# A change to a kernel

A Trainium2 kernel in raw Bass. Each change is traced through the code before it is run; then its result is given, and at the end why.

## The inputs

From the reference program:

~~~python
D_MODEL = 1024
BATCH = 1
SEQ = 256
DEPTH = 2
GRID_W = 64
CTX_LEN = 256
CHUNK = 64
GLA_HEADS = 4
GLA_DK = 64
GLA_DV = 128
GLA_GATE_RANK = 16
GLA_GATE_TAU = 16.0
ATT_Q_HEADS = 8
ATT_KV_HEADS = 2
ATT_HEAD_DIM = 64
ATT_GROUP = ATT_Q_HEADS // ATT_KV_HEADS
ROPE_AXIS_DIM = ATT_HEAD_DIM // 2
ROPE_THETA = 10000.0
Q_BLOCK = 128
HGRN_HEADS = 8
HGRN_DF = 128
HGRN_DV = D_MODEL // HGRN_HEADS
D_FF = ((8 * D_MODEL + 3 * 256 - 1) // (3 * 256)) * 256
EVEN_SIZES = (GLA_HEADS * GLA_DK, GLA_HEADS * GLA_DK, GLA_HEADS * GLA_DV, GLA_HEADS * GLA_DV, 2 * GLA_GATE_RANK,
              ATT_Q_HEADS * ATT_HEAD_DIM, ATT_KV_HEADS * ATT_HEAD_DIM, ATT_KV_HEADS * ATT_HEAD_DIM)
ODD_SIZES = (HGRN_HEADS * HGRN_DF,) * 3 + (HGRN_HEADS * HGRN_DV,) * 2
EVEN_MIX = GLA_HEADS * GLA_DV + ATT_Q_HEADS * ATT_HEAD_DIM
ODD_MIX = HGRN_HEADS * HGRN_DV
N_EVEN = (DEPTH + 1) // 2
N_ODD = DEPTH // 2
EPS = 1e-6
ADA_CHUNKS = 6
H_A = 8
Q_LORA = 256
KV_LORA = 128
NOPE_DIM = 64
def setup_inputs(seed=0):
    out = dict(first_inputs(seed))
    for name, value in second_inputs(seed + 1).items():
        if name != "x":
            out[name + "_2"] = value
    return out
def setup_inputs(seed=0):
    import zlib
    import numpy as np
    out = dict(_drawn_inputs(seed))
    spreads = {}
    factors = {'norm_post_mix': 3.748,
     'norm_pre_ffn': 3.39,
     'norm_post_ffn': 4.23,
     'gla_b_gate': 8.0,
     'gla_out_norm': 5.585,
     'att_q_norm': 8.0,
     'att_k_norm': 8.0,
     'hgrn_lower_bounds': 8.0,
     'hgrn_out_norm': 6.597,
     'norm1_g_2': 8.0,
     'norm2_g_2': 6.705,
     'mla_q_norm_g_2': 8.0,
     'mla_w_uq_2': 4.082,
     'mla_kv_norm_g_2': 8.0,
     'mla_qn_g_2': 8.0,
     'mla_kn_g_2': 8.0,
     's5_a_re_f_2': 64.0,
     's5_a_im_f_2': 59.496,
     's5_b_re_f_2': 64.0,
     's5_b_im_f_2': 64.0,
     's5_c_re_f_2': 64.0,
     's5_c_im_f_2': 64.0,
     's5_log_dt_f_2': 64.0,
     's5_a_re_b_2': 64.0,
     's5_a_im_b_2': 59.832,
     's5_b_re_b_2': 64.0,
     's5_b_im_b_2': 64.0,
     's5_c_re_b_2': 64.0,
     's5_c_im_b_2': 64.0,
     's5_log_dt_b_2': 64.0}
    for name, (base, spread) in spreads.items():
        noise = np.random.default_rng([zlib.crc32(name.encode()), seed]).standard_normal(out[name].shape)
        drawn = base * np.exp(spread * noise) if base else spread * noise
        out[name] = jnp.asarray(drawn.astype(out[name].dtype))
    for name, factor in factors.items():
        out[name] = (out[name] * factor).astype(out[name].dtype)
    return out
~~~

## The kernel

This version passes the check below. Parts that the changes do not touch are left out, as marked.

~~~python
from contextlib import ExitStack
import math
import numpy as np
import concourse.bass as bass
from concourse import mybir
F32 = mybir.dt.float32
U8 = mybir.dt.uint8
ALU = mybir.AluOpType
ACT = mybir.ActivationFunctionType
AX = mybir.AxisListType
D = 1024
KT = 8
T = 512
TC = 256
FF1 = 2816
FF2 = 4096
EPS = 1e-6
LEVELS = (64, 32, 16, 8, 4, 2, 1)
VEC = {}
def _vec_layout():
    at = 0
    for name, n in (
# ... lines 23 to 34 left out
NVEC = _vec_layout()
CST = {}
def _cst_layout():
    at = 0
    for name, n in (
        ("ident", 128), ("ones", 128), ("bd", 128), ("rotE", 128), ("rotM", 128), ("rotR", 128),
        ("smask", 516), ("distF", 512), ("distR", 512), ("mF", 128), ("mR", 128), ("bd32", 128),
        ("cosE", 256), ("sinE", 256), ("cosM", 256), ("sinM", 256), ("cosR", 256), ("sinR", 256),
    ):
        CST[name] = (at, n)
        at += n
    return at
NCST = _cst_layout()
class Lane:
    def __init__(self, name, sem):
        self.name, self.sem, self.items, self.n, self.held = name, sem, [], 0, []
    def do(self, f, after=(), mark=True, inc=1, sem=None):
        waits = list(after) + self.held
        self.held = []
        if mark:
            self.n += 1
        self.items.append([waits, f, self.sem if mark else None, 1])
        return (self.sem, self.n)
    def dma(self, out, in_, sem, after=()):
        waits = list(after) + self.held
        self.held = []
        self.items.append([waits, lambda e: e.dma_start(out, in_), sem, 16])
    def last(self):
        if self.items and self.items[-1][2] is None:
            self.n += 1
            self.items[-1][2] = self.sem
        return (self.sem, self.n)
# ... lines 67 to 81 left out
class Vec(Lane):
    def tt(self, out, a, b, op, after=()):
        return self.do(lambda e: e.tensor_tensor(out, a, b, op), after)
    def mul(self, out, a, b, after=()):
        return self.tt(out, a, b, ALU.mult, after)
    def add(self, out, a, b, after=()):
        return self.tt(out, a, b, ALU.add, after)
    def sub(self, out, a, b, after=()):
        return self.tt(out, a, b, ALU.subtract, after)
    def ts(self, out, a, s1, op0, s2=None, op1=None, after=()):
        if op1 is None:
            return self.do(lambda e: e.tensor_scalar(out, a, s1, None, op0), after)
        return self.do(lambda e: e.tensor_scalar(out, a, s1, s2, op0, op1), after)
    def stt(self, out, a, s, b, op0, op1, after=()):
        return self.do(lambda e: e.scalar_tensor_tensor(out=out, in0=a, scalar=s, in1=b, op0=op0, op1=op1), after)
    def copy(self, out, a, after=()):
        return self.do(lambda e: e.tensor_copy(out, a), after)
    def zero(self, out, after=()):
        return self.do(lambda e: e.memset(out, 0.0), after)
class Act(Lane):
    def act(self, out, a, func, scale=1.0, bias=0.0, accum=None, after=()):
        if accum is None:
            return self.do(lambda e: e.activation(out, a, func, bias=bias, scale=scale), after)
        return self.do(lambda e: e.activation(out, a, func, bias=bias, scale=scale, accum_out=accum), after)
    def copy(self, out, a, after=()):
        return self.do(lambda e: e.activation(out, a, ACT.Copy), after)
class Pe(Lane):
    def mm(self, out, lhsT, rhs, start, stop, after=(), mark=False):
        return self.do(lambda e: e.matmul(out, lhsT, rhs, start=start, stop=stop, skip_group_check=True), after, mark)
    def tr(self, out, a, ident, after=(), mark=False):
        return self.do(lambda e: e.transpose(out, a, ident), after, mark)
class Ring:
    def __init__(self, sp, slots, sems):
        self.sp, self.slots, self.sems = sp, slots, sems
        self.at, self.count, self.users = 0, [0] * len(slots), [[] for _ in slots]
    def load(self, *parts):
        i = self.at % len(self.slots)
        self.at += 1
        for k, (view, src) in enumerate(parts):
            self.sp.dma(view(self.slots[i]), src, self.sems[i], self.users[i] if k == 0 else ())
            self.count[i] += 16
        return i, (self.sems[i], self.count[i])
    def free(self, i, token):
        self.users[i] = [token]
    def scratch(self):
        i = self.at % len(self.slots)
        self.at += 1
        return i, list(self.users[i])
class Banks:
    def __init__(self, tiles):
        self.tiles, self.readers, self.at = tiles, [[] for _ in tiles], 0
    def take(self, lo=0, hi=8):
        i = lo + (self.at - lo) % (hi - lo)
        self.at = i + 1
        return i
    def free(self, i, *tokens):
        self.readers[i] = list(tokens)
class Program:
    def __init__(self, nc, ctx, io, stop=None):
        self.nc, self.ctx, self.io, self.stop = nc, ctx, io, stop
        sem = lambda n: ctx.enter_context(nc.semaphore(n))
        self.sb = lambda n, shape, dt=F32: ctx.enter_context(nc.sbuf_tensor("sb_" + n, shape, dt))
        self.pe, self.act, self.dve, self.pool, self.sp = (
            Pe("pe", sem("pe_n")), Act("act", sem("act_n")), Vec("dve", sem("dve_n")),
            Vec("pool", sem("pool_n")), Lane("sp", sem("sp_n")))
        self.vec = self.sb("vec", [128, NVEC])
        self.cst = self.sb("cst", [128, NCST])
        self.msk = self.sb("msk", [128, 15, 128], U8)
        self.X = self.sb("X", [128, KT, T])
        self.H = self.sb("H", [128, KT, T])
        self.SX = self.sb("SX", [128, 2, KT, 2])
        self.M = self.sb("M", [128, 48, 2])
        self.CO = self.sb("CO", [128, 4, 2, KT])
        self.RS = self.sb("RS", [128, T])
        self.NW = 22816
        self.R = self.sb("R", [128, self.NW])
        self.slots = [self.sb(f"slot{i}", [128, 4096]) for i in range(4)]
        self.ring = Ring(self.sp, self.slots, [sem(f"ring{i}") for i in range(4)])
        self.ps = [ctx.enter_context(nc.psum_tensor(f"ps{i}", [128, 512], F32)) for i in range(8)]
        self.read = [[] for _ in range(8)]
        self.turn = {}
        self.s_in, self.s_x, self.s_ld, self.s_out = sem("s_in"), sem("s_x"), sem("s_ld"), sem("s_out")
        self.n_ld = 0
        self.at = 0
    def alloc(self, *shape):
        n = int(np.prod(shape))
        assert self.at + n <= self.NW, (self.at, n)
        v = self.R[:, self.at:self.at + n]
        self.at += n
        if len(shape) == 2:
            v = v.rearrange("p (a b) -> p a b", b=shape[1])
        if len(shape) == 3:
            v = v.rearrange("p (a b c) -> p a b c", b=shape[1], c=shape[2])
        if len(shape) == 4:
            v = v.rearrange("p (a b c d) -> p a b c d", b=shape[1], c=shape[2], d=shape[3])
        return v
    def v(self, name, i=0, n=1):
        a, _ = VEC[name]
        return self.vec[:, a + i:a + i + n]
    def c(self, name, n=None, p0=0, p1=128):
        a, w = CST[name]
        return self.cst[p0:p1, a:a + (w if n is None else n)]
    def bank(self, lo=0, hi=8):
        i = lo + self.turn.get((lo, hi), 0) % (hi - lo)
        self.turn[lo, hi] = self.turn.get((lo, hi), 0) + 1
        return i, self.ps[i], list(self.read[i])
    def fence(self):
        lanes = (self.pe, self.act, self.dve, self.pool)
        tokens = [l.last() for l in lanes]
        for l in lanes:
            l.held = l.held + tokens
        self.phase = tokens
        self.read = [[] for _ in range(8)]
        self.at = 0
    def load(self, out, src):
        self.sp.dma(out, src, self.s_ld)
        self.n_ld += 16
        return (self.s_ld, self.n_ld)
    def wslot(self, W, c0, c1, l=None):
        n = c1 - c0
        src = W if l is None else W[l]
        view = lambda s: s[:, 0:KT * n].rearrange("p (k n) -> p k n", k=KT)
        i, tok = self.ring.load((view, src[:, c0:c1].rearrange("(k p) n -> p k n", p=128)))
        return i, view(self.slots[i]), tok
    def begin(self):
        io = self.io
        for out, name in ((self.vec[:, :], "vec"), (self.cst[:, :], "cst"), (self.msk[:, :, :], "msk")):
            self.sp.dma(out, io[name], self.s_in)
        t_in = (self.s_in, 48)
        self.sp.dma(self.X[:, :, :], io["xT"], self.s_x)
        self.t_x = (self.s_x, 16)
        for lane in (self.pe, self.act, self.dve, self.pool):
            lane.held.append(t_in)
        e = self.R[:, 0:32]
        a, _ = VEC["c"]
        src = self.vec[:, a:a + 32]
        t = self.act.act(e, src, ACT.Exp, scale=-1.0)
        t = self.dve.ts(e, e, 1.0, ALU.add, after=[t])
        t = self.dve.do(lambda g: g.reciprocal(self.R[:, 32:64], e), [t])
        src4 = src.rearrange("p (b w k) -> p b w k", b=2, w=2)
        r4 = self.R[:, 32:64].rearrange("p (b w k) -> p b w k", b=2, w=2)
        for b in range(2):
            for w in range(2):
                t = self.dve.mul(self.SX[:, b, :, w], src4[:, b, w, :], r4[:, b, w, :], after=[t])
        self.t_sx = t
        self.epsc = self.v("eps")
        self.act.held.append(self.t_x)
        self.dve.held.append(self.t_x)
    def mods(self, W, bias, blk, l, pre, post, pre2, post2):
        i, ps, rd = self.bank(7, 8)
        for g in range(12):
            s, view, tok = self.wslot(W, 512 * g, 512 * g + 512, l)
            for m in range(4):
                mt = 4 * g + m
                for k in range(KT):
                    tm = self.pe.mm(ps[:, 2 * mt:2 * mt + 2], view[:, k, 128 * m:128 * m + 128],
                                    self.SX[:, blk, k, :], k == 0, k == KT - 1,
                                    after=[tok, self.t_sx] + rd, mark=(k == KT - 1 and m == 3))
            self.ring.free(s, tm)
        P = ps[:, 0:96].rearrange("p (m w) -> p m w", w=2)
        bb = self.v(bias, 48 * l, 48)
        for w in range(2):
            t = self.dve.add(self.M[:, :, w], P[:, :, w], bb, after=[tm])
        self.read[i] = [t]
        for j, (idx, name, one) in enumerate(((1, pre, 1.0), (2, post, 0.0), (4, pre2, 1.0), (5, post2, 0.0))):
            for w in range(2):
                m = self.M[:, 8 * idx:8 * idx + 8, w]
                if name is None:
                    tc = self.dve.copy(self.CO[:, j, w, :], m, after=[t])
                else:
                    tc = self.dve.stt(self.CO[:, j, w, :], m, one, self.v(name, 8 * l, 8), ALU.add, ALU.mult, after=[t])
        self.t_co = tc
    def rstd(self, out, ps_view, n, after, eps=EPS):
        t = self.act.act(out, ps_view, ACT.Ln, scale=1.0 / n, bias=self.epsc[0:out.shape[0], 0:1], after=after)
        return self.act.act(out, out, ACT.Exp, scale=-0.5, after=[t]), t
    def norm_mod(self, n0, j, shift, after=()):
        n = T - n0
        i, ps, rd = self.bank(6, 7)
        for t in range(KT):
            ta = self.act.act(self.H[:, t, n0:T], self.X[:, t, n0:T], ACT.Square, after=after)
            tp = self.pe.mm(ps[:, 0:n], self.c("ones"), self.H[:, t, n0:T], t == 0, t == KT - 1,
                            after=[ta] + rd, mark=(t == KT - 1))
        te, tl = self.rstd(self.RS[:, 0:n], ps[:, 0:n], D, [tp])
        self.read[i] = [tl]
        self.t_h = [None] * KT
        for t in range(KT):
            tv = self.dve.mul(self.H[:, t, n0:T], self.X[:, t, n0:T], self.RS[:, 0:n], after=[te, tp])
            for w, a, b in ((1, 0, TC), (0, TC, T)):
                if b <= n0:
                    continue
                h = self.H[:, t, a:b]
                sc, sh = self.CO[:, j, w, t:t + 1], self.M[:, 8 * shift + t, w:w + 1]
                if t % 2:
                    tt = self.act.act(h, h, ACT.Identity, scale=sc, bias=sh, after=[tv, self.t_co])
                else:
                    tt = self.dve.ts(h, h, sc, ALU.mult, sh, ALU.add, after=[tv, self.t_co])
            self.t_h[t] = tt
    def resid(self, Y, n0, j, norm, after):
        n = T - n0
        if norm:
            i, ps, rd = self.bank(6, 7)
            for t in range(KT):
                ta = self.act.act(self.H[:, t, 0:n], Y[:, t, :], ACT.Square, after=[after[t]])
                tp = self.pe.mm(ps[:, 0:n], self.c("ones"), self.H[:, t, 0:n], t == 0, t == KT - 1,
                                after=[ta] + rd, mark=(t == KT - 1))
            te, tl = self.rstd(self.RS[:, 0:n], ps[:, 0:n], D, [tp])
            self.read[i] = [tl]
        for t in range(KT):
            tv = after[t]
            if norm:
                tv = self.dve.mul(Y[:, t, :], Y[:, t, :], self.RS[:, 0:n], after=[te, after[t]])
            for w, a, b in ((1, 0, TC), (0, TC, T)):
                if b <= n0:
                    continue
                self.dve.stt(self.X[:, t, a:b], Y[:, t, a - n0:b - n0], self.CO[:, j, w, t:t + 1],
                             self.X[:, t, a:b], ALU.mult, ALU.add, after=[tv, self.t_co])
    def fm(self, w, m0, m, n0, out, after, lo=0, hi=4, po=0, eng=None, K=KT, rhs=None, **kw):
        n = T - n0
        i, ps, rd = self.bank(lo, hi)
        for k in range(K):
            r = self.H[:, k, n0:T] if rhs is None else rhs(k)
            h = [self.t_h[k]] if rhs is None else []
            tm = self.pe.mm(ps[po:po + m, 0:n], w[:, k, m0:m0 + m], r, k == 0, k == K - 1,
                            after=list(after) + rd + h, mark=(k == K - 1))
        self.read[i] = [out(ps[po:po + m, 0:n], tm)]
        return tm
    def tm(self, w, c0, c1, jt, out, after, lo=0, hi=4):
        i, ps, rd = self.bank(lo, hi)
        for k in range(KT):
            tk = self.pe.mm(ps[:, 0:c1 - c0], self.H[:, k, 128 * jt:128 * jt + 128], w[:, k, c0:c1],
                            k == 0, k == KT - 1, after=list(after) + rd + [self.t_h[k]], mark=(k == KT - 1))
        self.read[i] = [out(ps[:, 0:c1 - c0], tk)]
        return tk
    def down(self, W, S, n, k_of, kt, after, Y):
        for k0 in range(0, kt, 4):
            kn = min(4, kt - k0)
            view = lambda s: s[:, 0:kn * D].rearrange("p (k n) -> p k n", k=kn)
            s, tok = self.ring.load((view, W[128 * k0:128 * (k0 + kn), :].rearrange("(k p) n -> p k n", p=128)))
            w = view(self.slots[s])
            for k in range(k0, k0 + kn):
                for t in range(KT):
                    tm = self.pe.mm(self.ps[t][:, 0:n], w[:, k - k0, 128 * t:128 * t + 128], k_of(k),
                                    k == 0, k == kt - 1, after=[tok] + list(after[k]) + (self.read[t] if k == 0 else []),
                                    mark=(k == kt - 1 or t == KT - 1))
                    if k == kt - 1:
                        lane = self.act if t % 2 else self.dve
                        self.read[t] = [lane.copy(Y[:, t, :], self.ps[t][:, 0:n], after=[tm])]
            self.ring.free(s, tm)
        return [self.read[t][0] for t in range(KT)]
    def ffn_swiglu(self, l, n0):
        n = T - n0
        self.fence()
        self.norm_mod(n0, 2, 3)
        G = self.alloc(22, n)
        tmp = [self.alloc(n) for _ in range(2)]
        io = self.io
# ... lines 338 to 350 left out
                def gate(ps, t, tb=tb, x=x):
                    t = self.act.act(tb, ps, ACT.Silu, after=[t] + free[x % 2])
                    got.append(t)
                    return t
                def up(ps, t, tb=tb, x=x):
                    t = self.dve.mul(G[:, x, :], ps, tb, after=[t, got[0]])
                    free[x % 2] = [t]
                    done.append([t])
                    return t
# ... lines 360 to 366 left out
    def fence_keep(self):
        at = self.at
        self.fence()
        self.at = at
    def ffn_sq(self, l, n0):
# ... lines 372 to 374 left out
        G = self.alloc(32, n)
# ... lines 376 to 381 left out
                def out(ps, t, x=x):
                    t = self.act.act(G[:, x, :], ps, ACT.Relu, after=[t])
                    done.append([self.pool.mul(G[:, x, :], G[:, x, :], G[:, x, :], after=[t])])
                    return t
                tm = self.fm(w, 128 * m, 128, n0, out, [tok], 0, 6)
            self.ring.free(s, tm)
        Y = self.alloc(KT, n)
# ... lines 389 to 391 left out
    def cumsum(self, B, g, after):
        n = B.shape[1] * B.shape[2]
        return self.dve.do(lambda e: e.tensor_tensor_scan(
            B.rearrange("p c x -> p (c x)"), self.c("smask", n), g.rearrange("p c x -> p (c x)"), 0.0,
            ALU.mult, ALU.add), after)
    def levels(self, *args):
        last = []
        for _ in self.levels_steps(*args, last):
            pass
        return last
    def levels_steps(self, q, ks, Bs, c0, nc, scale, heads, bufs, after, lo, hi, last):
        last += [None] * len(heads)
        for h, (pb, sz, P, dg) in enumerate(heads):
# ... lines 405 to 411 left out
            S = ps[:, 0:128 * nc].rearrange("p (c x) -> p c x", c=nc)
# ... lines 413 to 415 left out
        for s in range(2):
            B, k = Bs[s], ks[s]
            sh = 1 - s
            for li, L in enumerate(LEVELS):
                u = self.turn.get("lvl", 0)
                self.turn["lvl"] = u + 1
                E, U, V = bufs[u % len(bufs)]
# ... lines 423 to 432 left out
                for h, (pb, sz, P, dg) in enumerate(heads):
                    i, ps, rd = self.bank(lo, hi)
                    for c in range(nc):
                        cs = slice(128 * c, 128 * c + 128)
                        tm = self.pe.mm(ps[:, cs], U[pb:pb + sz, cs], V[pb:pb + sz, cs], True, True,
                                        after=[tu, tv] + rd, mark=(c == nc - 1))
                    mk = self.msk[:, 7 * s + li:7 * s + li + 1, :].broadcast_to([128, nc, 128])
                    S = ps[:, 0:128 * nc].rearrange("p (c x) -> p c x", c=nc)
                    last[h] = self.dve.do(lambda e, P=P, mk=mk, S=S: e.copy_predicated(P, mk, S), [tm, last[h]])
# ... lines 442 to 444 left out
    def across(self, ks, Bs, scale, W, after):
        out = []
        for s in range(2):
# ... lines 448 to 450 left out
            P = w.shape[0]
# ... lines 452 to 458 left out
            T_ = lambda c: e[:, c:c + 1]
            K_ = lambda c: w[:, 128 * c:128 * c + 128]
# ... lines 461 to 469 left out
    def queries(self, q, Bs, c0, nc, scale, Q, after):
        out = []
        for s in range(2):
            B = Bs[s][:, c0:c0 + nc]
            e = Q[s]
            e3 = e.rearrange("p (c x) -> p c x", c=nc)
            P = e.shape[0]
# ... lines 477 to 483 left out
    def cross_scores(self, pb, sz, W, Q, q0, dst, after, lo, hi, chunks=(0, 1, 2, 3)):
        K = lambda s, j: W[s][pb:pb + sz, 128 * j:128 * j + 128]
        X = lambda s, j: W[2 + s][pb:pb + sz, j, :]
# ... lines 487 to 491 left out
        for a in range(0, len(todo), 4):
# ... lines 493 to 499 left out
            for n, (J, I) in enumerate(part):
                out.append(self.act.copy(dst(J, I), ps[:, 128 * n:128 * n + 128], after=[tm] + self.free_cross))
            self.read[i] = [out[-1]]
        return out
    def readout(self, o, og, gain, dst, n, after, tmp, lo, hi, dv=128, mat="ones"):
        r, sq = tmp
        ta = self.act.act(sq, o, ACT.Square, after=after)
        i, ps, rd = self.bank(lo, hi)
        tp = self.pe.mm(ps[:, 0:n], self.c(mat), sq, True, True, after=[ta] + rd, mark=True)
        te, tl = self.rstd(r, ps[:, 0:n], dv, [tp] + after)
        self.read[i] = [tl]
        t = self.dve.mul(dst, o, r, after=[te, ta] + after)
        t2 = self.dve.stt(dst, dst, gain, og, ALU.mult, ALU.mult, after=[t] + after)
        return t, t2
    def rms_heads(self, x, mat, K, n, dh, gain, after, tmp, lo, hi):
        r, sq = tmp
        ta = self.act.act(sq[0:K], x, ACT.Square, after=after)
        i, ps, rd = self.bank(lo, hi)
        tp = self.pe.mm(ps[0:K, 0:n], self.c(mat, K, 0, K), sq[0:K], True, True, after=[ta] + rd, mark=True)
        te, tl = self.rstd(r[0:K], ps[0:K, 0:n], dh, [tp] + after)
        self.read[i] = [tl]
        t = self.dve.stt(x, x, gain, r[0:K], ALU.mult, ALU.mult, after=[te] + after)
        return t
    def rope(self, x, K, mat, cs, sn, after, tmp, lo, hi):
        i, ps, rd = self.bank(lo, hi)
        tp = self.pe.mm(ps[0:K, 0:TC], self.c(mat, K, 0, K), x, True, True, after=after + rd, mark=True)
        t1 = self.dve.mul(tmp[0:K], ps[0:K, 0:TC], self.c(sn, None, 0, K), after=[tp] + after)
        self.read[i] = [t1]
        t2 = self.dve.mul(x, x, self.c(cs, None, 0, K), after=[tp])
        return self.dve.add(x, x, tmp[0:K], after=[t1, t2])
    def attend(self, q, k, sz, pb, vv, dst, q0, nq, nk, scale, after, st, lo, hi, po):
        for c in range(nq):
# ... lines 532 to 549 left out
            lane = self.act if u % 2 else self.dve
            t6 = lane.copy(PT[:, 0:nk], ps[:, 0:nk], after=[tm] + st["fpt"][u % 2])
            self.read[i] = [t6]
            i, ps, rd = self.bank(lo, hi)
# ... lines 554 to 556 left out
            st["fpt"][u % 2] = [tm]
            st["out"] = self.act.copy(dst(c), ps[po:po + 64, 0:128], after=[tm])
            self.read[i] = [st["out"]]
    def att_state(self, n):
        self.turn["att"] = 0
        return {"P": [self.alloc(T) for _ in range(2)], "PT": [self.alloc(T) for _ in range(2)],
                "m": self.alloc(n), "r": self.alloc(2 * n), "fp": [[], []], "fpt": [[], []]}
    def even(self):
        io = self.io
        W = io["even_w_in"][0]
# ... lines 567 to 591 left out
        for j in range(4):
            tl = self.tm(w, 160, 288, j, lambda ps, t, j=j: self.act.copy(va[:, j, :], ps, after=[t]), [tok])
        self.ring.free(s, tl)
        s, w, tok = self.wslot(W, 512, 1024)
        for j in range(4):
            tl = self.tm(w, 0, 512, j, lambda ps, t, j=j: self.act.copy(vg[:, j, :], ps, after=[t]), [tok])
        self.ring.free(s, tl)
        s, w, tok = self.wslot(W, 1568, 2080)
# ... lines 600 to 607 left out
        MIX = self.H
# ... lines 609 to 615 left out
        for m in range(2):
            for d in range(2):
# ... lines 618 to 627 left out
                B = Bf[:, 2 * d + m, :].rearrange("p (c x) -> p c x", x=129)
# ... lines 629 to 631 left out
        SC = 1.0 / 16.0
        bufs = [(self.alloc(T), self.alloc(T), self.alloc(T)) for _ in range(1)]
        WW = [self.alloc(T), self.alloc(T), self.alloc(3, 128), self.alloc(3, 128), self.alloc(4), self.alloc(4)]
        QQ = [self.alloc(T), self.alloc(T)]
# ... lines 636 to 640 left out
        PP = [self.slots[si][:, 2048 * h:2048 * h + 2048].rearrange("p (j x) -> p j x", j=4) for h in range(2)]
# ... lines 642 to 688 left out
        Y = self.alloc(KT, T)
# ... lines 690 to 692 left out
    def diag_view(self, si, off):
        v = self.slots[si][:, off:off + 640].unsqueeze(1).broadcast_to([128, 4, 640])
        v = v[:, :, 0:128]
        return bass.AP(v.tensor, v.offset, [list(v.ap[0]), [640, 4], [1, 128]])
    def finish(self):
        self.fence()
        tokens, self.phase = self.phase, None
        self.sp.dma(self.io["outX"], (self.H if 'mix' in self.stop else self.X)[:, :, :] if self.stop else self.X[:, :, TC:T], self.s_out, tokens)
        self.sp.items.append([[(self.s_out, 16)], None, None, 0])
        with self.nc.Block() as block:
            @block.sync
            def _(e):
                self.sp.play(e)
            @block.gpsimd
            def _(e):
                self.pool.play(e)
            @block.scalar
            def _(e):
                self.act.play(e)
            @block.tensor
            def _(e):
                self.pe.play(e)
            @block.vector
            def _(e):
                self.dve.play(e)
    def together(self, *gens):
        gens = list(gens)
        while gens:
            for g in list(gens):
                if next(g, self) is self:
                    gens.remove(g)
    def odd(self):
        io = self.io
        W = io["odd_w_in"][0]
        self.fence()
        self.norm_mod(0, 0, 0)
        V, MIX = self.alloc(4, D), self.alloc(KT, TC)
        for g in range(2):
            s, w, tok = self.wslot(W, 3072 + 512 * g, 3584 + 512 * g)
            for j in range(4):
                dst = V[:, j, 512 * g:512 * g + 512]
                tl = self.tm(w, 0, 512, j, lambda ps, t, dst=dst: self.act.copy(dst, ps, after=[t]), [tok], 0, 2)
            self.ring.free(s, tl)
        e, p = self.alloc(4, 8), self.alloc(4, 8)
# ... lines 737 to 751 left out
        for _ in range(2):
            sets.append(dict(q=self.alloc(TC), og=self.alloc(TC), k=[self.alloc(T), self.alloc(T)],
                             B=[self.alloc(4, 129), self.alloc(4, 129)]))
# ... lines 755 to 758 left out
        WW = [self.alloc(T), self.alloc(T), self.alloc(3, 128), self.alloc(3, 128), self.alloc(4), self.alloc(4)]
        QQ = [self.alloc(TC), self.alloc(TC)]
        PB = self.alloc(4 * TC)
        PP = PB.rearrange("p (j x) -> p j x", j=4)
# ... lines 763 to 768 left out
        def project(h):
            u = h % 2
            S = sets[u]
# ... lines 772 to 778 left out
                def silu(ps, t, a=a, key=key):
                    t = self.act.act(sg[a], ps, ACT.Sigmoid, after=[t] + gf[a])
                    t = self.dve.mul(S[key], ps, sg[a], after=[t] + done[u])
                    gf[a] = [t]
                    toks.append(t)
                    return t
# ... lines 785 to 835 left out
        if self.stop == "oddmix":
            self.act.copy(self.H[:, :, TC:T], MIX)
            return
        Y = self.alloc(KT, TC)
# ... lines 840 to 842 left out
    def mla(self):
        io = self.io
        W = io["w_in_2"][0]
        self.fence()
        self.sp.dma(self.X[:, :, 0:TC], io["x2T"], self.s_x, self.phase)
        self.norm_mod(0, 0, 0, after=[(self.s_x, 32)])
        cp = lambda dst, sc=None: (lambda ps, t: self.act.act(dst, ps, ACT.Copy, scale=sc or 1.0, after=[t]))
# ... lines 850 to 863 left out
        for j in range(4):
            tl = self.tm(w, 0, 512, j, lambda ps, t, j=j: self.act.copy(rv[:, j, :], ps, after=[t]), [tok])
        self.ring.free(s, tl)
        s, w, tok = self.wslot(W, 1952, 2464)
# ... lines 868 to 871 left out
        MIX = self.H
# ... lines 873 to 875 left out
        QH, KH = self.alloc(4, T), self.alloc(4, T)
# ... lines 877 to 893 left out
        for j in range(4):
            i, ps, rd = self.bank(0, 4)
            tm = self.pe.mm(ps[:, :].rearrange("p (h x) -> p h x", x=64), ckv[:, 128 * j:128 * j + 128], v3, True, True,
                            after=[tk, tok] + rd, mark=True)
            tv = self.act.copy(vv[:, j, :], ps[:, :], after=[tm])
            self.read[i] = [tv]
        free = []
        for half in range(2):
            prev = [tv, tk]
            for x in range(4):
# ... lines 904 to 906 left out
                def outq(ps, t, q=q):
                    got.append(self.act.copy(q, ps, after=[t] + free))
                    return got[-1]
                self.fm(wu, 96 * h, 96, 0, outq, [tok, tn], 0, 4, K=2, rhs=lambda kk: cq[:, kk, :])
                i, ps, rd = self.bank(0, 4)
                tm = self.pe.mm(ps[0:64, :], wk[:, 128 * h:128 * h + 64], ckv, True, True, after=[tok, tk] + rd, mark=True)
                t1 = self.act.copy(KH[0:64, x, :], ps[0:64, :], after=[tm] + free)
                self.read[i] = [t1]
                t2 = self.pool.copy(KH[64:96, x, :], kr[64:96, :], after=free)
                for y, gain, dep in ((q, "mqn", [got[0]]), (k, "mkn", [t1, t2])):
                    t = self.rms_heads(y, "ones", 96, T, 96, self.v(gain)[0:96], dep + prev, tmp, 0, 4)
# ... lines 918 to 949 left out
        PJ = self.alloc(4, T)
        o, sq, r = self.alloc(T), self.alloc(T), self.alloc(T)
        dfree, pfree, ofree, ffree = [], [], [], []
        B_ = lambda x, m: x[:, 128 * m:128 * m + 128]
        for m in range(4):
            oi, ops, ord_ = self.bank(6, 8)
            for hh in range(2):
# ... lines 957 to 963 left out
                u3 = g.add(B_(DJ[0], 0), B_(DJ[0], 0), t1, after=[u1, u2])
                g.copy(B_(DJ[1], 1), B_(DJ[0], 0), after=[u3])
                g.copy(B_(DJ[0], 1), B_(F, 1))
                g.copy(B_(DJ[1], 0), B_(R_, 1))
                g.add(B_(DJ[0], 2), B_(F, 2), B_(R_, 2))
                g.add(B_(DJ[1], 3), B_(F, 2), B_(R_, 2))
# ... lines 970 to 985 left out
                pfree = [tm]
            to = self.act.copy(o, ops[:, :], after=[tm] + ofree)
            self.read[oi] = [to]
            i, ps, rd = self.bank(4, 6)
# ... lines 990 to 1003 left out
        Y = self.alloc(KT, T)
# ... lines 1005 to 1007 left out
    def cmul(self, o, a, b, t1, t2, after, sign=1):
        g, h = self.dve, self.pool
        x1 = g.mul(o[0], a[0], b[0], after=after)
        x2 = h.mul(t1, a[1], b[1], after=after)
        x3 = g.mul(o[1], a[0], b[1], after=after)
        x4 = h.mul(t2, a[1], b[0], after=after)
        ops = (ALU.subtract, ALU.add) if sign == 1 else (ALU.add, ALU.subtract)
        y1 = g.tt(o[0], o[0], t1, ops[0], after=[x1, x2])
        y2 = g.tt(o[1], o[1], t2, ops[1], after=[x3, x4])
        return y2
    def s5(self):
# ... lines 1019 to 1028 left out
        LW = self.slots[sl[0][0]][:, :].rearrange("p (f t x) -> p f t x", f=4, t=8)
# ... lines 1030 to 1033 left out
        Y = sc_[:, 2048:4096].rearrange("p (f n) -> p f n", f=8)
        fr = sl[0][1] + sl[1][1] + sl[2][1]
        U = self.H
# ... lines 1037 to 1040 left out
        for d in range(2):
            if d:
                self.fence_keep()
                free = self.phase
            self.sp.dma(ldt, io["s5v"][d].rearrange("i p q -> p i q"), self.s_ld, free)
            self.sp.dma(sb_[:, 2:4], io["s5m"][d][2:4].rearrange("i p q x -> p i q x"), self.s_ld, free)
            for i in range(2):
                self.sp.dma(Br[i], io["s5m"][d][i], self.s_ld, free)
            self.n_ld += 64
            tl = [(self.s_ld, self.n_ld)]
            V_, A_ = self.dve, self.act
            ar, ai, ld = (ldt[:, i, :] for i in range(3))
# ... lines 1053 to 1057 left out
            t8 = A_.act(r8, re, ACT.Exp, scale=8.0, after=[t1])
            t = V_.ts(k, th, float(np.float32(1 / (2 * math.pi))), ALU.mult, after=[t])
            t = V_.ts(k, k, 12582912.0, ALU.add, after=[t])
            t = V_.ts(k, k, -12582912.0, ALU.add, after=[t])
# ... lines 1062 to 1065 left out
            t = A_.act(x, th, ACT.Abs, after=[t])
            t = V_.ts(x, x, -1.0, ALU.mult, float(np.float32(math.pi / 2)), ALU.add, after=[t])
            tc = A_.act(c, x, ACT.Sin, after=[t])
            p = lambda j: (aw[:, 0, j, :], aw[:, 1, j, :])
# ... lines 1070 to 1114 left out
            W = big[:, 0:8192].rearrange("p (f s i x) -> p f s i x", f=4, s=8, i=2)
# ... lines 1116 to 1118 left out
            for fh in range(2):
# ... lines 1120 to 1125 left out
                for s_ in range(8):
# ... lines 1127 to 1130 left out
                    for i in range(2):
                        bi, ps, rd = self.bank(0, 8)
                        for f in range(4):
                            lh = rm[i][:, 128 * f:128 * f + 128]
                            tm = self.pe.mm(ps[:, 128 * f:128 * f + 128], lh, self.c("ident"), True, True,
                                            after=[t] + rd, mark=(f == 3))
                        te = self.act.copy(W[:, :, s_, i, :], ps[:, :].rearrange("p (f x) -> p f x", f=4),
                                           after=[tm] + wfree)
                        self.read[bi] = [te]
                    rfree[s_ % 2] = [tm]
                for j in range(4):
                    for i in range(2):
# ... lines 1143 to 1156 left out
                        lane = (self.act, self.dve)[i]
                        t = lane.copy(dst, ps[:, 0:256], after=[tm] + free)
                        self.read[b] = [t]
                        tw.append(t)
# ... lines 1161 to 1172 left out
            y2 = g.sub(T2, T2, Vr, after=[x3, x4])
            tr_ = g.copy(v3(Vi), r8.unsqueeze(2).broadcast_to([128, 32, 64]), after=[x2, x3, t8])
            tr_ = g.zero(v3(Vi)[:, :, 0:1], after=[tr_])
            z1 = g.do(lambda e: e.tensor_tensor_scan(Vr, Vi, T1, 0.0, ALU.mult, ALU.add), [tr_, y1, y2])
# ... lines 1177 to 1183 left out
            XR, XI = v3(Vi), v3(Vr)
            CA = [big[:, 4608 * i:4608 * i + 4608].rearrange("p (k j f x) -> p k j f x", k=9, j=4, f=4) for i in range(2)]
# ... lines 1186 to 1188 left out
            for fh in range(2):
# ... lines 1190 to 1200 left out
                for f in range(4):
                    bi, ps, rd = self.bank(0, 4)
                    for j in range(4):
                        q = 8 * j + 4 * fh + f
                        for i in range(2):
                            tm = self.pe.mm(ps[32 * j:32 * j + 32, 0:256].rearrange("p (t x) -> p t x", x=32),
                                            Bb[i][:, q, :], CA[i][:, 0:8, j, f, :], i == 0, i == 1,
                                            after=[t, tB] + rd, mark=(j == 3 and i == 1))
                    src = ps[:, 0:256].rearrange("p (t x) -> p t x", x=32).unsqueeze(2).broadcast_to([128, 8, 4, 32])
                    mk = bd32.rearrange("p (j x) -> p j x", j=4).unsqueeze(1).broadcast_to([128, 8, 4, 32])
                    tl_.append(self.dve.mul(LW[:, f].rearrange("p t (j x) -> p t j x", j=4), src, mk,
                                            after=[tm] + lfree + free))
                    self.read[bi] = [tl_[-1]]
                for f in range(4):
                    F_ = 4 * fh + f
# ... lines 1216 to 1219 left out
                    for tau in range(8):
                        self.pe.mm(o[:, tau:8, :], LW[:, f, tau, :], lat[:, 0:8 - tau, :], tau == 0, False,
                                   after=[tl_[f]] + rd)
                    for j in range(4):
                        q = 8 * j + F_
                        for s_ in range(8):
                            for i, XX in enumerate((XR, XI)):
                                tm = self.pe.mm(o[32 * j:32 * j + 32, s_, :], CA[i][:, s_ + 1, j, f, :],
                                                XX[:, q, 31:63], False, s_ == 7 and i == 1, after=[tx],
                                                mark=(j == 3 and s_ == 7 and i == 1))
                    yf = Y[:, F_, :]
                    if d == 0:
                        ty = self.dve.copy(yf.rearrange("p (n s) -> p s n", s=8), o, after=[tm] + free)
                    else:
                        yv = yf[:, 255::-1].rearrange("p (n s) -> p s n", s=8)
                        ty = self.dve.add(yv, o, yv, after=[tm])
                    self.read[bi] = [ty]
                cfree = lfree = [tm]
        self.fence_keep()
        self.at = 0
        G = self.alloc(KT, TC)
        O = self.alloc(KT, TC)
        sgm = [self.alloc(TC), self.alloc(TC)]
        tg = []
        for f in range(8):
            t = self.dve.stt(Y[:, f, :], U[:, f, TC:T], self.v("s5d", f), Y[:, f, :], ALU.mult, ALU.add)
            tg.append(self.act.act(G[:, f, :], Y[:, f, :], ACT.Gelu_apprx_tanh, after=[t]))
        for i, _ in sl:
            self.ring.free(i, tg[-1])
        sfree = [[], []]
        ys = []
        for g_ in range(4):
            view = lambda s: s[:, :].rearrange("p (u k n) -> p u k n", u=2, k=KT)
            Wg = io["s5_w_glu_2"][0]
            s, tok = self.ring.load(*[
                (lambda s, a=a: view(s)[:, a], Wg[:, D * a + 256 * g_:D * a + 256 * g_ + 256].rearrange("(k p) n -> p k n", p=128))
                for a in range(2)])
            w = view(self.slots[s])
            for m in range(2):
                xx = 2 * g_ + m
                def zb(ps, t, xx=xx):
                    t = self.act.act(sgm[xx % 2], ps, ACT.Sigmoid, after=[t] + sfree[xx % 2])
                    sfree[xx % 2] = [t]
                    return t
                def za(ps, t, xx=xx):
                    t = self.dve.mul(O[:, xx, :], ps, sgm[xx % 2], after=[t] + sfree[xx % 2])
                    sfree[xx % 2] = [t]
                    ys.append(t)
                    return t
                rh = lambda k: G[:, k, :]
                self.fm(w[:, 1], 128 * m, 128, TC, zb, [tok, tg[-1]], 0, 6, rhs=rh)
                tm = self.fm(w[:, 0], 128 * m, 128, TC, za, [tok, tg[-1]], 0, 6, rhs=rh)
            self.ring.free(s, tm)
        if self.stop == "s5mix":
            for f in range(8):
                self.dve.copy(self.H[:, f, TC:T], O[:, f, :], after=ys)
            return
        self.resid(O, TC, 1, False, ys)
def constants():
    c = np.zeros((128, NCST), np.float32)
    def put(name, a, rows=128):
        at, n = CST[name]
        c[:rows, at:at + a.shape[1]] = a
    p = np.arange(128)
    x = np.arange(512)
    put("ident", np.eye(128, dtype=np.float32))
    put("ones", np.ones((128, 128), np.float32))
    put("bd", (p[:, None] // 64 == p[None, :] // 64).astype(np.float32))
    put("bd32", (p[:, None] // 32 == p[None, :] // 32).astype(np.float32))
    r = np.zeros((128, 128), np.float32)
    r[p[1::2], p[0::2]] = -1
    r[p[0::2], p[1::2]] = 1
    put("rotE", r)
    r = np.zeros((128, 128), np.float32)
    a = 64 + np.arange(16)
    r[a + 16, a] = -1
    r[a, a + 16] = 1
    put("rotM", r)
    r = np.zeros((128, 128), np.float32)
    a = np.concatenate([np.arange(32), 64 + np.arange(32)])
    r[a + 32, a] = -1
    r[a, a + 32] = 1
    put("rotR", r)
    m = np.ones((128, 516), np.float32)
    m[:, ::129] = 0
    put("smask", m)
    put("distF", np.maximum(x[None] - p[:, None], 0).astype(np.float32))
    put("distR", np.maximum(128 * (x[None] // 128) + p[:, None] - x[None] % 128, 0).astype(np.float32))
    put("mF", (p[None] >= p[:, None]).astype(np.float32))
    put("mR", (p[:, None] > p[None]).astype(np.float32))
    f4 = np.float32
    n = np.arange(256)
    row, col = (n // 64).astype(f4), (n % 64).astype(f4)
    inv = (f4(10000.0) ** (-np.arange(0, 32, 2, dtype=f4) / f4(32))).astype(f4)
    ang = np.concatenate([row[:, None] * inv, col[:, None] * inv], -1).astype(f4)
    fe = (p % 64) // 2
    put("cosE", np.cos(ang)[:, fe].T.astype(f4))
    put("sinE", np.sin(ang)[:, fe].T.astype(f4))
    f = (f4(10000.0) ** (-np.arange(8, dtype=f4) / f4(8))).astype(f4)
    ang = np.concatenate([row[:, None] * f, col[:, None] * f], -1).astype(f4)
    co, si = np.ones((128, 256), f4), np.zeros((128, 256), f4)
    for half in range(2):
        co[64 + 16 * half:80 + 16 * half] = np.cos(ang).T
        si[64 + 16 * half:80 + 16 * half] = np.sin(ang).T
    put("cosM", co)
    put("sinM", si)
    th = (f4(10000.0) ** (-np.arange(32, dtype=f4) / f4(32))).astype(f4)
    ang = (n.astype(f4)[:, None] * th).astype(f4)
    put("cosR", np.cos(ang)[:, p % 32].T.astype(f4))
    put("sinR", np.sin(ang)[:, p % 32].T.astype(f4))
    k = np.zeros((128, 15, 128), np.uint8)
    for li, L in enumerate(LEVELS):
        same = p[:, None] // (2 * L) == p[None] // (2 * L)
        late = (p // L) % 2 == 1
        k[:, li] = same & ~late[:, None] & late[None]
        k[:, 7 + li] = same & late[:, None] & ~late[None]
    k[:, 14] = np.eye(128)
    return c, k
def layouts(a):
    f = lambda x: np.ascontiguousarray(x)
    vec = np.zeros((128, NVEC), np.float32)
    def put(name, x, rows=128):
        at, n = VEC[name]
        assert x.shape == (rows, n), (name, x.shape)
        vec[:rows, at:at + n] = x
    col = lambda x: np.asarray(x).reshape(-1, 128).T
    put("c", col(a["c"]))
    put("cc", col(a["c_ctx"]))
    put("c2", col(a["c_2"]))
    put("cc2", col(a["c_ctx_2"]))
    put("mod_b", col(a["mod_b"]))
    put("ada_b", col(a["ada_b_2"]))
    for n, m in (("pre_mix", "norm_pre_mix"), ("post_mix", "norm_post_mix"), ("pre_ffn", "norm_pre_ffn"),
                 ("post_ffn", "norm_post_ffn"), ("n1", "norm1_g_2"), ("n2", "norm2_g_2"), ("gla_b", "gla_b_gate"),
                 ("gla_n", "gla_out_norm"), ("lb", "hgrn_lower_bounds"), ("hg_n", "hgrn_out_norm"),
                 ("mq_n", "mla_q_norm_g_2"), ("mkv_n", "mla_kv_norm_g_2"), ("s5d", "s5_d_2")):
        put(n, col(a[m]))
    put("aq_n", np.tile(np.asarray(a["att_q_norm"]).reshape(64, 1), (2, 1)))
    put("ak_n", np.tile(np.asarray(a["att_k_norm"]).reshape(64, 1), (2, 1)))
    put("mqn", np.asarray(a["mla_qn_g_2"]).reshape(96, 1), 96)
    put("mkn", np.asarray(a["mla_kn_g_2"]).reshape(96, 1), 96)
    put("lgf", np.tile(np.asarray(a["ret_lg_f_2"]).reshape(1, 8), (128, 1)))
    put("lgb", np.tile(np.asarray(a["ret_lg_b_2"]).reshape(1, 8), (128, 1)))
    put("eps", np.full((128, 1), EPS, np.float32))
    put("one", np.ones((128, 1), np.float32))
    gw = np.zeros((32, 2, 256), np.float32)
    for d in range(2):
        gw[16 * d:16 * d + 16, d] = np.asarray(a["gla_w_gate"])[0, d]
    fm = lambda x: np.asarray(x).reshape(-1, 8, 128).transpose(2, 1, 0)
    xT = np.concatenate([fm(a["ctx"]), fm(a["x"])], 2)
    cst, msk = constants()
    out = {"vec": vec, "cst": cst, "msk": msk, "xT": f(xT), "x2T": f(fm(a["ctx_2"])), "gla_gw": gw.reshape(32, 512)}
    g = np.array([[8 * ff + 2 * j + h for h in range(2)] for j in range(4) for ff in range(8)])
    s5v = np.zeros((2, 3, 128, 32), np.float32)
    s5m = np.zeros((2, 4, 128, 32, 32), np.float32)
    for i, d in enumerate("fb"):
        for n, name in enumerate(("s5_a_re_", "s5_a_im_")):
            x = np.asarray(a[name + d + "_2"])[0]
            s5v[i, n] = x[g].transpose(1, 2, 0).reshape(128, 32)
        s5v[i, 2] = np.repeat(np.asarray(a["s5_log_dt_" + d + "_2"])[0][g].T, 64, 0)
        for n, name in enumerate(("s5_b_re_", "s5_b_im_", "s5_c_re_", "s5_c_im_")):
            x = np.asarray(a[name + d + "_2"])[0][g]
            if n >= 2:
                x = x.transpose(0, 1, 3, 2)
            for h in range(2):
                s5m[i, n, 64 * h:64 * h + 64, :, 16 * h:16 * h + 16] = x[:, h].transpose(1, 0, 2)
    out["s5v"], out["s5m"] = s5v, s5m
    for name in WEIGHTS:
        out[name] = f(np.asarray(a[name]))
    return out
WEIGHTS = ("mod_w", "even_w_in", "even_w_out", "odd_w_in", "odd_w_out", "ffn_w_gate", "ffn_w_up", "ffn_w_down",
           "ada_w_2", "mlp_w1_2", "mlp_w2_2", "w_in_2", "mla_w_uq_2", "mla_w_ukv_2", "w_out_2", "s5_w_glu_2")
def build(nc, shapes, stop=None):
    io = {}
    for name, (shape, dt) in shapes.items():
        io[name] = nc.dram_tensor(name, shape, dt, kind="ExternalInput").ap()
    n = T if stop else TC
    io["outX"] = nc.dram_tensor("outX", (128, KT, n), F32, kind="ExternalOutput").ap()
    with ExitStack() as ctx:
        p = Program(nc, ctx, io, stop)
        run_program(p, stop)
def run_program(p, stop):
    steps = [
        ("even", lambda: (p.begin(), p.mods(p.io["mod_w"], "mod_b", 0, 0, "pre_mix", "post_mix", "pre_ffn", "post_ffn"),
                          p.even())),
        ("ffn0", lambda: p.ffn_swiglu(0, 0)),
        ("odd", lambda: (p.mods(p.io["mod_w"], "mod_b", 0, 1, "pre_mix", "post_mix", "pre_ffn", "post_ffn"), p.odd())),
        ("ffn1", lambda: p.ffn_swiglu(1, TC)),
        ("mla", lambda: (p.mods(p.io["ada_w_2"], "ada_b", 1, 0, "n1", None, "n2", None), p.mla())),
        ("mlp0", lambda: p.ffn_sq(0, 0)),
        ("s5", lambda: (p.mods(p.io["ada_w_2"], "ada_b", 1, 1, "n1", None, "n2", None), p.s5())),
        ("mlp1", lambda: p.ffn_sq(1, TC)),
    ]
    for name, f in steps:
        f()
        if stop and name == stop.replace("mix", ""):
            break
    p.finish()
def kernel(**inputs):
    import concourse.bacc as bacc
    from concourse.bass_utils import run_bass_kernel_spmd
    arrays = layouts(inputs)
    nc = bacc.Bacc("TRN2", target_bir_lowering=False, num_devices=1)
    build(nc, {n: (x.shape, mybir.dt.from_np(x.dtype)) for n, x in arrays.items()})
    r = run_bass_kernel_spmd(nc, [arrays], core_ids=[0])
    out = r.results[0]["outX"]
    return np.ascontiguousarray(out.transpose(2, 1, 0).reshape(1, TC, D))
~~~

## The check

Each version is built for the chip and then run in the instruction-level simulator with its race detector on. The run must end, and the outputs must be finite and agree with the reference within bounds. A version can fail by a data race, a semaphore race, a deadlock, NaN or inf, wrong values, a read of memory that it has not written, or a refusal by the build. The simulator fills memory that was never written with NaN and refuses most reads of bytes that still belong to an earlier tile.

## Change 1, to the kernel above

~~~diff
--- before.py
+++ after.py
@@ -194,7 +194,7 @@
         self.read = [[] for _ in range(8)]
         self.at = 0
     def load(self, out, src):
-        self.sp.dma(out, src, self.s_ld)
+        self.sp.dma(out, src, self.s_ld, self.phase)
         self.n_ld += 16
         return (self.s_ld, self.n_ld)
     def wslot(self, W, c0, c1, l=None):
@@ -205,7 +205,7 @@
         return i, view(self.slots[i]), tok
     def begin(self):
         io = self.io
-        for out, name in ((self.vec[:, :], "vec"), (self.cst[:, :], "cst"), (self.msk[:, :, :], "msk")):
+        for out, name in ((self.vec[:, :], "vec"), (self.cst[:, :], "cst"), (self.R[:, 64:64 + 1920].rearrange("p (a b) -> p a b", b=128), "msk")):
             self.sp.dma(out, io[name], self.s_in)
         t_in = (self.s_in, 48)
         self.sp.dma(self.X[:, :, :], io["xT"], self.s_x)
@@ -224,6 +224,7 @@
             for w in range(2):
                 t = self.dve.mul(self.SX[:, b, :, w], src4[:, b, w, :], r4[:, b, w, :], after=[t])
         self.t_sx = t
+        self.dve.copy(self.msk[:, :, :], self.R[:, 64:64 + 1920].rearrange("p (a b) -> p a b", b=128))
         self.epsc = self.v("eps")
         self.act.held.append(self.t_x)
         self.dve.held.append(self.t_x)
@@ -1327,7 +1328,7 @@
     ang = (n.astype(f4)[:, None] * th).astype(f4)
     put("cosR", np.cos(ang)[:, p % 32].T.astype(f4))
     put("sinR", np.sin(ang)[:, p % 32].T.astype(f4))
-    k = np.zeros((128, 15, 128), np.uint8)
+    k = np.zeros((128, 15, 128), np.float32)
     for li, L in enumerate(LEVELS):
         same = p[:, None] // (2 * L) == p[None] // (2 * L)
         late = (p // L) % 2 == 1
~~~

### Trace

1. Hunks in order.
 - `load`: the `s_ld` DMA on sp now waits on `self.phase`; the count still rises by 16.
 - `begin`, DMA tuple: the mask lands in `R[:, 64:1984]`, viewed as 15 x 128, instead of `self.msk`; semaphore `s_in`.
 - `begin`, after `t_sx`: a new DVE copy takes that view into the U8 tile `self.msk`.
 - `constants`: the host mask `k` becomes float32 of the same shape, so `io["msk"]` does too.

2. DMA legality and size. `R` is F32 and `io["msk"]` gets its dtype from `mybir.dt.from_np(x.dtype)`, now float32, so the transfer on sp casts nothing. The Trainium skill's DMA page gives casting to GpSimd's path only, so this matters. 1984 - 64 = 1920 = 15 * 128, and both sides are [128, 15, 128]. R holds 22816 columns; nothing runs past it, and no tile grows.

3. Does the copy see all of the mask? `s_in` receives three DMAs of 16 each, and `t_in = (self.s_in, 48)` is still the whole sum. `lane.held.append(t_in)` goes to DVE, and its first item, `self.dve.ts(e, e, 1.0, ALU.add, after=[t])`, takes it. The copy is later in the same DVE stream and is issued only after that wait passed. A partial count such as 32 cannot satisfy 48, so the staging bytes have landed.

4. Is the copy legal, with right values? `e.tensor_copy(out, a)` has F32 SBUF in and U8 SBUF out, a cast VectorE carries out. The values are 0.0 and 1.0: the booleans `same & ...` and `np.eye(128)`. The bytes equal the earlier uint8 ones, and `mk` still reads a U8 tile.

5. Who else touches R[64:1984] before the copy ends? In `begin` the other R users are `self.R[:, 0:32]` and `self.R[:, 32:64]`; column 64 is the first staged one, so there is no overlap. `mods` uses slots, one PSUM bank, SX, M and CO, never R. Weight DMAs go to `self.slots`. No collision before the first phase.

6. Does the first phase overwrite the staging too early? The copy goes through `do` with mark, so it adds 1 to `dve_n`; the later `mods` operations raise the count further. At a fence, `tokens = [l.last() for l in lanes]` includes DVE's final count, and every compute lane holds all four. Any compute write through `alloc` from column 0 is thus behind the copy's completion. The sp lane is not in `lanes`, so a DMA into R would need its own wait. `load` could be such a DMA, for example for `gla_gw`; the new argument `self.phase` holds it on the same tokens. That closes the write-after-read for every caller of `load` after a fence.

7. Is `self.phase` defined when `load` first runs? `__init__` does not set it; `fence` does. `begin` and `mods` call `sp.dma` and `ring.load`, not `self.load`. The start of `even` is left out (lines 567 to 591), so the place of its fence against any load is not printed; `odd` and `mla` both fence directly after binding `W`. `finish` sets phase to None, and no load follows.

8. Can the extra sp wait lock up? Phase tokens name items appended before the fence. Those items depend on ring DMAs already in the sp list, for instance the 12 `wslot` loads of `mods`, which sp issues before the load. A ring load behind it is needed only by later items. Pool with no items gives (pool_n, 0), which is already met. No cycle follows.

9. Is the mask read ordered after its new DVE write? `copy_predicated(P, mk, S)` waits on `[tm, last[h]]`, neither naming the copy. The Trainium skill's VectorE page warns that a DRAIN does not protect a same-engine read after write. However, the fence puts DVE's own token into `self.dve.held`, and the next DVE item waits on it, long before the levels. The copy's count is below that token. `play` is left out and how it emits waits is not guessed. This read is covered by the fence.

10. Semaphore accounting: `n_ld` stays +16 per load, s5 still adds 64 for its four DMAs, and `dve_n` counts follow `self.n` automatically, so tokens shift consistently.

11. Weighing: no fault is established. The riskiest new access is the reuse of R[64:1984] by a DMA in the first phase, closed by `self.sp.dma(out, src, self.s_ld, self.phase)`. The remaining doubt lies in unprinted lines of `even`. The forecast is a pass.

Verdict before the run: it passes the check (chance of passing: 93 in 100).

### Result

The version passed the check.

## Why change 1 passed

A near version failed with a data race:

~~~text
RaceCondition: Single-core race (core 0)
WRITE(sb_R) without proper synchronization with prior op READ(sb_R) which is DVE instruction #7, but this WRITE is only synchronized with DVE instructions through #6. The current op is SDMA packets on HWDGE queue of SP (qSPDynamicHW) engines 0,1,2,3,4,5,6,7,8,9,10,11,12,13,14,15 (#16 on engine 0).
Prior Instruction I-13570 : DVE TensorCopy out=[dt.uint8@sb_msk_set:[[1920, 128], [1, 1920]]] in=[dt.float32@sb_R_set+64:[[22816, 128], [1, 1920]]]  update:S[dve_n]++1
[cut]
~~~

From that version to this one:

~~~diff
--- before.py
+++ after.py
@@ -195,5 +195,5 @@
         self.at = 0
     def load(self, out, src):
-        self.sp.dma(out, src, self.s_ld)
+        self.sp.dma(out, src, self.s_ld, self.phase)
         self.n_ld += 16
         return (self.s_ld, self.n_ld)
~~~

The change makes `R[:, 64:64 + 1920]` a staging area. The added DVE copy reads it, and the first phase then allocates R again from column 0. The weakest place is a DMA on sp into that area. `fence` hands its tokens to pe, act, dve and pool only, so sp inherits no wait. `self.sp.dma(out, src, self.s_ld, self.phase)` gives sp those tokens, and the DVE token covers the copy.

The near version lacks only that argument. Its message names the pair: DVE instruction #7, a TensorCopy from `sb_R_set+64` to `sb_msk_set`, against a later write of `sb_R` from SP's queue. In `begin`, one `ts`, one reciprocal and four multiplies make six DVE instructions, and the copy is the seventh. Ordering through #6 likely comes by way of ring reuse: `mods` loads 12 times into four slots, later loads wait for matmuls, and these wait for `self.t_sx`, the sixth. Nothing on that path names the copy. The DMA is likely a `load` call in the omitted part of `even`, because that method is the only difference.

The deciding rule comes from the code, and the message confirms it: fence tokens reach sp only when passed explicitly.

On a chip. No chip run of this version is shown, and a pass in the simulator leaves that open.

The trace in hindsight. The forecast was right. Step 6 decided it: "The sp lane is not in `lanes`", and `self.phase` puts the DMA behind the copy. Step 7 rested on left-out lines, since the place of the first fence in `even` is not printed. The passing run settles that `self.phase` existed when `load` needed it, and bears out step 8, which found no lock-up. Step 6 offered `gla_gw` only as an example of a load into R; the message shows that an SP DMA does write R but does not name its source. Step 9 left `play` open; the simulator reported no race on the mask read.

To carry over. When data is staged in a scratch area that a later phase allocates again, check every DMA into that area for a wait on the staging reader's completion; a fence held only by compute lanes does not order the DMA-issuing lane.
